# A change to a kernel

A Trainium2 kernel in raw Bass. Each change is traced through the code before it is run; then its result is given, and at the end why.

## The inputs

From the reference program:

~~~python
D_MODEL = 1024
BATCH = 1
SEQ = 256
DEPTH = 2
GRID_W = 64
CTX_LEN = 256
EPS = 1e-6
M_HEADS = 4
M_DH = D_MODEL // M_HEADS
M_WIDTH = M_HEADS * M_DH
M_CHUNK = 128
A_HEADS = 8
A_DH = D_MODEL // (2 * A_HEADS)
A_WIDTH = A_HEADS * 2 * A_DH
Q_BLOCK = 128
ROPE_BASE = 10000.0
H_WIDTH = D_MODEL
H_EMB = 33
H_FFN = 64
H_DECAY_MIN_PCT = 0.3
H_DECAY_MAX_PCT = 1.5
SHORT_CONV = 3
N_EXPERTS = 32
N_GROUPS = 4
TOPK_GROUPS = 1
TOP_K = 2
D_EXPERT = 512
MOE_BLOCK = 128
IN_SPLITS = (M_WIDTH, M_WIDTH, M_WIDTH, M_WIDTH, 4 * M_HEADS,
             A_WIDTH, A_WIDTH, A_WIDTH,
             H_WIDTH, H_WIDTH, H_WIDTH,
             3 * D_MODEL)
D_IN = sum(IN_SPLITS)
kernel_name = 'hybrid_mlstm_diffattn_hyena_moe_dit'
~~~

The reference program's inputs, by name, type and shape:

~~~text
x: float32 [1, 256, 1024]
c: float32 [1, 1024]
ctx: float32 [1, 256, 1024]
c_ctx: float32 [1024]
mod_w: float32 [2, 1024, 6144]
mod_b: float32 [2, 6144]
norm1_g: float32 [2, 1024]
norm2_g: float32 [2, 1024]
w_in: float32 [2, 1024, 13328]
merge_b: float32 [2, 3072]
m_conv_w: float32 [2, 3, 2048]
m_conv_b: float32 [2, 2048]
m_gate_b: float32 [2, 16]
m_norm_g: float32 [2, 256]
a_qnorm_g: float32 [2, 64]
a_knorm_g: float32 [2, 64]
a_lambda: float32 [2, 4, 64]
a_subln_g: float32 [2, 128]
h_conv_w: float32 [2, 3, 3072]
h_conv_b: float32 [2, 3072]
h_ffn_w1: float32 [2, 33, 64]
h_ffn_b1: float32 [2, 64]
h_ffn_w2: float32 [2, 64, 64]
h_ffn_b2: float32 [2, 64]
h_ffn_w3: float32 [2, 64, 2048]
h_freq: float32 [2, 64]
h_decay: float32 [2, 2048]
h_bias: float32 [2, 1024]
w_br_m: float32 [2, 1024, 1024]
w_br_a: float32 [2, 1024, 1024]
w_br_h: float32 [2, 1024, 1024]
w_out: float32 [2, 1024, 1024]
router_w: float32 [1024, 32]
router_b: float32 [32]
e_w1: float32 [2, 32, 1024, 512]
e_w3: float32 [2, 32, 1024, 512]
e_w2: float32 [2, 32, 512, 1024]
~~~

## The kernel

This version passes the check below. Parts that the changes do not touch are left out, as marked.

~~~python
import math
from contextlib import ExitStack, contextmanager
import numpy as np
import concourse.bass as bass
from concourse import mybir
P = 128
D = 1024
KC = D // P
SEQ = 256
NTOK = 2 * SEQ
DEPTH = 2
EPS = 1e-6
M_HEADS, M_DH = 4, 256
A_HEADS, A_DH = 8, 64
# ... lines 15 to 19 left out
SORTED = TOP_K * NTOK
# ... lines 21 to 30 left out
C_N1, C_N2, C_MB = 0, 8, 16
# ... lines 32 to 35 left out
N_COLS = 217
SH1, SC1, G1, SH2, SC2, G2 = (8 * i for i in range(6))
def pairs(eng, n, body):
    with eng.Fori(0, n // 2) as i:
        for s in range(2):
            body(i * 2 + s, s)
def prefetch(sp, n, load, free, early, tile_in):
    for s in range(2):
        early.hand_over(sp, s, tile_in[s])
    with sp.Fori(0, n // 2 - 1) as i:
        for s in range(2):
            free(i * 2 + s)
            load(i * 2 + (s + 2), s)
class Early:
    def __init__(self, nc, n):
        self.sems = [nc.alloc_semaphore(f"early_in{i}") for i in range(n)]
        self.counts = [0] * n
    def issue(self, sp, i, dst, src):
        sp.dma_start(dst, src).then_inc(self.sems[i], 16)
        self.counts[i] += 16
# ... lines 56 to 61 stand in the diff
    def then(self, ins):
        ins.then_inc(self.sem, 1)
        self.n += 1
    def wait(self):
        self.eng.wait_ge(self.sem, self.base + self.n)
class Core:
    def __init__(self, A):
        self.A = A
@contextmanager
def stage(nc, *names):
    sems = [nc.alloc_semaphore(name) for name in names]
    yield sems
    for s in sems:
        nc.sync.sem_clear(s)
    nc.all_engine_barrier()
    for s in sems:
        nc.release_semaphore(s)
def accumulate(pe, out, lhs, rhs, n):
    for k in range(n):
        last = pe.matmul(out, lhs(k), rhs(k), start=(k == 0), stop=(k == n - 1))
    return last
# ... lines 83 to 89 left out
def split_accumulate(pe, out, lhs, rhs, n, before=None):
# ... lines 91 to 95 left out
        pe.matmul(out, l_lo, r_hi, start=False, stop=False)
        last = pe.matmul(out, l_hi, r_lo, start=False, stop=(k == n - 1))
    return last
def hyena_tile(K, l, u, s):
    return K.ring(s), K.A["d_wh"][l, bass.ds(u, 1)].rearrange("a p n -> p (a n)")
def merge_tile(K, l, branch, u, s):
    return K.ring(s, KC * 256), K.A["d_wm"][l, branch, bass.ds(u, 1)].rearrange("a p n -> p (a n)")
def out_tile(K, l, u, s):
    return K.ring(s, KC * 256), K.A["d_wo"][l, bass.ds(u, 1)].rearrange("a p n -> p (a n)")
def attention_tile(K, l, u, s):
# ... lines 106 to 196 stand in the diff
    nt = ns * SEQ
    with stage(nc, "meaned", "rooted", "rstd_done", "scaled", "normed") as (
            meaned, rooted, rstd_done, scaled, normed), nc.Block() as block:
        total = K.ps[:, 4, t0:NTOK]
        rstd = K.f(198, NTOK)[:, t0:NTOK]
        @block.scalar
        def _(act):
            act.wait_ge(meaned, 1)
            act.activation(rstd, rstd, ACT.Sqrt).then_inc(rooted, 1)
            for k in range(KC):
                act.wait_ge(scaled, k + 1)
                for s in range(2 - ns, 2):
                    t = slice(s * SEQ, s * SEQ + SEQ)
                    act.activation(K.H[:, k, t], K.H[:, k, t], ACT.Identity, scale=K.gain[:, l, half, k, s:s + 1],
                                   bias=K.mod[:, 48 * l + SH2 + k, s:s + 1]).then_inc(normed, 1)
            act.wait_ge(normed, KC * ns)
        @block.vector
        def _(v):
            v.tensor_scalar(rstd, total, 1.0 / D, EPS, ALU.mult, ALU.add).then_inc(meaned, 1)
            v.wait_ge(rooted, 1)
            v.reciprocal(rstd, rstd).then_inc(rstd_done, 1)
            v.wait_ge(rstd_done, 1)
            for k in range(KC):
                v.tensor_tensor(K.H[:, k, t0:], K.X[:, k, t0:], rstd, ALU.mult).then_inc(scaled, 1)
def filter_consts(K, l):
    A = K.A
    return [(K.f(180, SEQ)[0:H_EMB, :], A["d_zT"]), (K.f(181, H_FFN)[0:H_EMB, :], A["d_fw1"][l]),
            (K.f(181.25, H_FFN)[0:H_FFN, :], A["d_fw2"][l]), (K.f(181.5, 2), A["d_negt"]),
# ... lines 225 to 239 stand in the diff
        turns_i = K.i(121, SEQ)[0:H_FFN, :]
        turns = K.f(122, SEQ)[0:H_FFN, :]
        hid = [K.f(123, SEQ)[0:H_FFN, :], K.f(124, SEQ)[0:H_FFN, :]]
        hid_all, w3_all = K.f(124, SEQ), K.f(182, 2 * D)
        fix = K.f(125, SEQ)[0:H_FFN, :]
        decay = [K.f(126, 512), K.f(128, 512)]
        taps = K.f(130, 2 * 2 * D).rearrange("p (t n) -> p t n", t=2)
# ... lines 247 to 271 stand in the diff
                    if q >= 4:
# ... lines 273 to 278 stand in the diff
                    last = pe.matmul(K.ps[:, 6 - c // 4, c % 4 * P:c % 4 * P + P], taps2[:, q // 2, (q % 2) * D + c * P:(q % 2) * D + c * P + P],
                                     K.ones, start=(q == 0), stop=(q == 3))
            last.then_inc(taps_summed, 1)
            pe.wait_ge(rn_step, 5)
            pe.wait_ge(meaned, 1)
            for q in range(8):
                cs, ft, half = q // 4, q // 2 % 2, q % 2
                bank = (0, 1, 2, 3, 4, 5, 7, 6)[q]
                last = accumulate(pe, K.ps[:, bank, :], lambda t: K.dft[:, cs, t, ft * P:ft * P + P],
                                  lambda t: sums[:, t, cs * D + half * 512:cs * D + half * 512 + 512], 2)
                last.then_inc(spectra_done, 1)
# ... lines 290 to 296 stand in the diff
                v.wait_ge(layer_done, i + 1)
                ch.then(v.tensor_scalar(arg, K.ps[0:H_FFN, i, 0:SEQ], K.cols[0:H_FFN, l, b:b + 1],
                                        K.cols[0:H_FFN, l, C_FREQ:C_FREQ + 1], ALU.add, ALU.mult))
                ch.wait()
                ch.then(v.tensor_scalar(turns_i, arg, 1.0 / (2 * math.pi), None, ALU.mult))
                ch.wait()
                ch.then(v.tensor_copy(turns, turns_i))
                ch.wait()
                for part in (two_pi_hi, two_pi_lo):
                    ch.then(v.scalar_tensor_tensor(out=arg, in0=turns, scalar=-part, in1=arg, op0=ALU.mult, op1=ALU.add))
                    ch.wait()
                for op, bound, turn in ((ALU.is_gt, math.pi, -2 * math.pi), (ALU.is_lt, -math.pi, 2 * math.pi)):
                    ch.then(v.tensor_scalar(fix, arg, bound, turn, op, ALU.mult))
                    ch.wait()
                    ch.then(v.tensor_tensor(arg, arg, fix, ALU.add))
# ... lines 312 to 322 stand in the diff
            for q in range(8):
                v.wait_ge(decay_done, q + 1)
# ... lines 325 to 330 stand in the diff
            for i in range(2):
                v.tensor_scalar(K.rn[:, 4 * i:4 * i + 4], K.ps[:, 6 - i, :].rearrange("p (c n) -> p c n", n=P)[:, :, 0], EPS, None,
                                ALU.add).then_inc(rn_step, 1)
            v.memset(taps[0:1, 0, D:2 * D], 0.0).then_inc(rn_step, 1)
            v.wait_ge(rn_step, 3)
            v.tensor_tensor(sums[:, :, 0:D], taps[:, :, 0:D], taps[:, :, D:2 * D], ALU.add).then_inc(rn_step, 1)
            v.tensor_tensor(sums[:, :, D:2 * D], taps[:, :, 0:D], taps[:, :, D:2 * D], ALU.subtract).then_inc(rn_step, 1)
            v.wait_ge(acts, 5)
            v.reciprocal(K.rn, K.rn).then_inc(rn_step, 1)
            for k in range(KC):
                v.wait_ge(h_rounded, k + 1)
                remainder(v, K.Hlo[:, k, :], raw[:, k, :], K.Hhi[:, k, :]).then_inc(h_split, 1)
            v.wait_ge(rn_step, 6)
# ... lines 344 to 354 stand in the diff
            for q in range(8):
                if q >= 2:
                    act.wait_ge(taps_made, q - 1)
                act.activation(decay[q % 2], delta[:, (q % 4) * 512:(q % 4) * 512 + 512], ACT.Exp,
                               scale=neg_t[:, q // 4:q // 4 + 1]).then_inc(decay_done, 1)
            act.wait_ge(taps_made, 8)
            for q in range(4):
                act.activation(taps2[:, q // 2, (q % 2) * D:(q % 2) * D + D], taps[:, q // 2, (q % 2) * D:(q % 2) * D + D],
                               ACT.Square).then_inc(acts, 1)
# ... lines 364 to 380 left out
            for q in range(8):
                cs, ft, half = q // 4, q // 2 % 2, q % 2
# ... lines 383 to 387 left out
def stage_hyena(nc, K, l):
    t0, ns = spans(l)
    nt = ns * SEQ
    names = ("tile_in0", "tile_in1", "tile_used", "projected", "centred", "convolved", "z_ready", "z_turned",
             "z_copied", "analysed", "mixed", "synthesised", "descaled", "unit_out", "chain", "w_rounded", "w_split")
    with stage(nc, *names) as (tile_in0, tile_in1, tile_used, projected, centred, convolved, z_ready, z_turned,
                               z_copied, analysed, mixed, synthesised, descaled, unit_out, chain, w_rounded,
                               w_split), nc.Block() as block:
        tile_in = [tile_in0, tile_in1]
# ... lines 397 to 417 left out
        def _(sp):
            def load(u, s):
                sp.dma_start(*hyena_tile(K, l, u, s)).then_inc(tile_in[s], 16)
            prefetch(sp, KC, load, lambda u: sp.wait_ge(w_split, u * 3 + 3), K.early, tile_in)
            for s in range(2):
                sp.wait_ge(w_split, (KC - 2 + s) * 3 + 3)
                K.early.issue(sp, s, *merge_tile(K, l, 2, s, s))
# ... lines 425 to 474 left out
        def _(act):
# ... lines 476 to 483 left out
            def unit(u, s, more=True):
# ... lines 485 to 508 left out
        def _(v):
# ... lines 510 to 516 left out
            def unit(u, s, more=True):
                ch = Chain(v, chain, u * CHAIN)
                for j, out in enumerate((x0[s], x1, vv)):
                    src, dst = seqs(projection(j, s)), seqs(out)
# ... lines 521 to 546 left out
                ch.wait()
# ... lines 548 to 550 left out
            with v.Fori(0, KC // 2 - 1) as i:
                for s in range(2):
                    unit(i * 2 + s, s)
            for s in range(2):
                unit(KC - 2 + s, s, more=False)
# ... lines 556 to 565 stand in the diff
        th = [K.f(104 + 2 * s, nt) for s in range(2)]
        @block.sync
# ... lines 568 to 573 stand in the diff
            prefetch(sp, KC, load, lambda u: sp.wait_ge(w_split, u + 1), K.early, tile_in)
            for s in range(2):
                sp.wait_ge(w_split, KC - 1 + s)
                if branch != 1:
                    K.early.issue(sp, s, *(attention_tile if branch == 2 else out_tile)(K, l, s, s))
        @block.tensor
        def _(pe):
            pe.sem_inc(merged, 2)
            def unit(u, s, split_now=False):
                w_hi, w_lo = W[s]
                pe.wait_ge(w_split, u + 1)
                pe.wait_ge(merged, u + 1)
                split_accumulate(pe, K.ps[:, 2 * s, 0:nt], lambda k: (w_hi[:, k, P:], w_lo[:, k, P:]),
                                 lambda k: (K.Hhi[:, k, t0:], K.Hlo[:, k, t0:]), KC).then_inc(projected, 1)
                split_accumulate(pe, K.ps[:, 2 * s + 1, 0:nt], lambda k: (w_hi[:, k, 0:P], w_lo[:, k, 0:P]),
                                 lambda k: (y_hi[:, k, t0:], y_lo[:, k, t0:]), KC,
                                 (lambda k: pe.wait_ge(y_split, k + 1)) if split_now else None).then_inc(projected, 1)
# ... lines 591 to 596 left out
        def _(act):
            def weights(u, s):
                act.wait_ge(tile_in[s], (u - s) * 8 + 16)
                round_off(act, W[s][0], raw[s]).then_inc(w_rounded, 1)
            weights(0, 0)
# ... lines 602 to 607 stand in the diff
                act.activation(th[s], K.ps[:, 2 * s, 0:nt], ACT.Tanh, scale=0.5,
                               bias=K.half_mb[:, l, bass.ds(u + 8 * branch, 1)]).then_inc(tanh_done, 1)
                if more:
                    act.wait_ge(projected, u * 2 + 2)
                    weights(u + 2, s)
# ... lines 613 to 618 left out
        def _(v):
            def weights(u, s):
                v.wait_ge(w_rounded, u + 1)
                remainder(v, W[s][1], raw[s], W[s][0]).then_inc(w_split, 1)
            weights(0, 0)
            for k in range(KC):
# ... lines 625 to 632 stand in the diff
                                       op1=ALU.mult).then_inc(gated, 1)
                if more:
                    weights(u + 2, s)
                v.wait_ge(gated, u + 1)
                if first:
                    v.tensor_scalar(y, th[s], 0.5, None, ALU.mult).then_inc(merged, 1)
# ... lines 639 to 649 stand in the diff
    nt = ns * SEQ
    with stage(nc, "tile_in0", "tile_in1", "projected", "added", "squared", "summed", "w_rounded", "w_split", "y_rounded",
               "y_split") as (tile_in0, tile_in1, projected, added, squared, summed, w_rounded, w_split, y_rounded,
                              y_split), nc.Block() as block:
        tile_in = [tile_in0, tile_in1]
# ... lines 655 to 658 left out
        def _(sp):
            def load(u, s):
                sp.dma_start(*out_tile(K, l, u, s)).then_inc(tile_in[s], 16)
            prefetch(sp, KC // 2, load, lambda u: sp.wait_ge(w_split, u + 1), K.early, tile_in)
            for dst, src in moe_consts(K, l):
                K.early.issue(sp, 3, dst, src)
            for n, (dst, src) in enumerate(expert_tiles(K, l, 0, 0)):
                K.early.issue(sp, n // 2, dst, src)
# ... lines 667 to 725 left out
def stage_attention(nc, K, l):
    t0, ns = spans(l)
# ... lines 728 to 731 left out
    names = ("consts_in", "tile_in0", "tile_in1", "lam_step", "lam_sum", "q_projected", "k_projected", "v_projected",
             "squared", "v_copied", "summed", "rooted", "normed", "rotated", "roped", "scored", "maxed", "exped",
             "weighted", "turned", "copied", "mixed", "o_squared", "o_summed", "o_rooted", "unit_out", "chain", "acts",
             "q_split", "zeroed", "root_logs", "o_logs", "w_rounded", "w_split", "vt_copied", "v_turned")
    with stage(nc, *names) as (consts_in, tile_in0, tile_in1, lam_step, lam_sum, q_projected, k_projected, v_projected,
# ... lines 737 to 739 left out
        tile_in = [tile_in0, tile_in1]
# ... lines 741 to 753 left out
        st = K.f(134, 8 * nq).rearrange("p (n k c) -> p n k c", k=4, c=2)
# ... lines 755 to 763 left out
        def _(sp):
            sp.dma_start(rope, K.A["d_rope"]).then_inc(consts_in, 16)
            def load(u, s):
                sp.dma_start(*attention_tile(K, l, u, s)).then_inc(tile_in[s], 16)
            prefetch(sp, KC, load, lambda u: sp.wait_ge(w_split, u * 3 + 3), K.early, tile_in)
            for s in range(2):
                sp.wait_ge(w_split, (KC - 2 + s) * 3 + 3)
                K.early.issue(sp, s, *merge_tile(K, l, 1, s, s))
            sp.wait_ge(consts_in, 16)
        @block.tensor
        def _(pe):
# ... lines 775 to 782 left out
            def products(j, t, ks):
# ... lines 784 to 972 left out
        def _(v):
# ... lines 974 to 997 left out
            def unit(u, s, first=False, then=True):
# ... lines 999 to 1047 left out
            unit(KC - 3, 1)
            unit(KC - 2, 0, then=False)
            unit(KC - 1, 1, then=False)
# ... lines 1051 to 1057 stand in the diff
    with stage(nc, *names) as (weights_in, masks_in, projected, biased, logged, acts, scanned, turned, spread,
                               copied, w_rounded, w_split), nc.Block() as block:
        wg = K.f(196, KC * P).rearrange("p (k c) -> p k c", k=KC)
        wg_hi, wg_lo = halves(K, 170, 174, KC * P, KC)
        sel = K.f(124, 8 * P).rearrange("p (r m) -> p r m", r=8)
# ... lines 1063 to 1065 left out
        B, A, M, E, zero = (K.f(114 + 2 * i, NTOK)[0:36, :] for i in range(5))
        M_all = K.f(118, NTOK)
        @block.sync
# ... lines 1069 to 1077 stand in the diff
            split_accumulate(pe, K.ps[:, 0, :], lambda k: (wg_hi[:, k, :], wg_lo[:, k, :]),
                             lambda k: (K.Hhi[:, k, :], K.Hlo[:, k, :]), KC).then_inc(projected, 1)
            pe.wait_ge(scanned, 9)
            pe.wait_ge(acts, 3)
            for j, rows in enumerate((A, E)):
                for t in range(4):
                    last = pe.transpose(K.ps[:, 1, (j * 4 + t) * 36:(j * 4 + t) * 36 + 36], rows[:, t * P:t * P + P],
                                        K.ident[0:36, 0:36])
            last.then_inc(turned, 1)
# ... lines 1087 to 1092 stand in the diff
            act.preload_act_table_set(LN_EXP)
            act.wait_ge(weights_in, 16)
            round_off(act, wg_hi, wg).then_inc(w_rounded, 1)
            act.wait_ge(biased, 3)
            act.activation(mag[64:100, :], mag[64:100, :], ACT.Exp, scale=-1.0).then_inc(acts, 1)
# ... lines 1098 to 1100 left out
            act.activation(E, E, ACT.Exp, scale=-1.0).then_inc(acts, 1)
            for r in range(8):
                act.wait_ge(spread, r + 1)
                act.activation(K.neg_m[:, r, :], K.ps[:, 2 + r % 4, :], ACT.Copy).then_inc(copied, 1)
            act.wait_ge(copied, 8)
        @block.vector
        def _(v):
# ... lines 1108 to 1143 left out
            cols = K.ps[:, 1, 0:288].rearrange("p (j t r) -> p j t r", j=2, t=4)
            v.tensor_copy(K.gate_cols, cols).then_inc(logged, 1)
            v.wait_ge(logged, 5)
def stage_mlstm(nc, K, l):
    t0, ns = spans(l)
    nt = ns * SEQ
    tiles = list(range(4 - 2 * ns, 4))
# ... lines 1151 to 1153 left out
    with stage(nc, *names) as (raw_in0, raw_in1, w_rounded, w_split, qk_projected, centred, tapped, tanhed, qk_ready, v_projected,
# ... lines 1155 to 1163 left out
        first = [t0, t0, 0, 0]
        th = K.f(194, NTOK)
# ... lines 1166 to 1180 left out
        def _(sp):
            for n in range(2):
                K.early.hand_over(sp, n, raw_in[n])
            for n in range(2, TOTAL // 2):
                sp.wait_ge(w_split, 2 * n - 2)
                sp.dma_start(*mlstm_tile(K, l, n)).then_inc(raw_in[n % 2], 16)
        @block.tensor
        def _(pe):
# ... lines 1189 to 1221 left out
            def mix(h):
                for n, (t, d) in enumerate(outs):
# ... lines 1224 to 1227 left out
                    src = sources(t, d)
# ... lines 1229 to 1397 left out
    t0, ns = spans(l)
    tiles = list(range(4 - 2 * ns, 4))
# ... lines 1400 to 1405 left out
        def _(sp):
            for s in range(2):
                K.early.issue(sp, s, *merge_tile(K, l, 0, s, s))
        @block.scalar
        def _(act):
            for i, t in enumerate(tiles):
                for h in range(M_HEADS):
                    last = act.activation(junk, K.hs[:, t, h, :], ACT.Square, accum_out=sums[:, i, h:h + 1])
                    last.then_inc(squared, 1)
                    act.wait_ge(squared, i * M_HEADS + h + 1)
            act.wait_ge(root_step, 1)
            act.activation(sums, sums, ACT.Sqrt).then_inc(rooted, 1)
        @block.tensor
        def _(pe):
            for c in range(KC):
                pe.wait_ge(scaled, nt * (c // 2 + 1))
                if c >= 2:
                    pe.wait_ge(unit_out, c - 1)
                for i, t in enumerate(tiles):
                    last = pe.transpose(K.ps[:, c % 2, i * P:i * P + P], K.hs[:, t, c // 2, c % 2 * P:c % 2 * P + P], K.ident)
                last.then_inc(turned, 1)
# ... lines 1427 to 1452 left out
def stage_moe(nc, K, l):
    t0, ns = spans(l)
    nt = ns * SEQ
    T = nt // P
    A = TOP_K * nt
    SC = A // P
    S = SLOT if ns == 2 else SLOT // 2
# ... lines 1460 to 1467 left out
    with stage(nc, *names) as (consts_in, w2_in0, w2_in1, logits, exped, routed, counted, h_turned,
# ... lines 1469 to 1477 left out
        th = [K.f(28 + 2 * s, 4 * S) for s in range(2)]
# ... lines 1479 to 1522 left out
            def _(sp):
                K.early.hand_over(sp, 3, consts_in)
                K.early.hand_over(sp, 0, raw_in0)
                for p in range(1, 4):
                    sp.sem_inc(raw_in[p], 16)
                K.early.hand_over(sp, 1, w2_in0)
# ... lines 1529 to 1658 left out
            def _(sp):
                n = number(sp)
                with sp.Fori(0, n_over) as b:
                    with sp.If(n > b):
                        e = sp.value_load(ints[0:1, bass.ds(b + OVER_E, 1)], min_val=0, max_val=N_EXP - 1)
                        sp.wait_ge(o_down, b)
                        for dst, src in expert_tiles(K, l, e, 1):
                            sp.dma_start(dst, src).then_inc(o_in, 16)
# ... lines 1667 to 2011 left out
        with nc.Block() as block:
# ... lines 2013 to 2015 left out
            half = K.f(168, A)
            slot_iota = K.f(32, A)
            @block.sync
            def _(sp):
                sp.dma_start(slot_iota, K.A["d_slots"][:, 0:A]).then_inc(consts_in, 16)
                if l + 1 < DEPTH:
                    for dst, src in filter_consts(K, l + 1):
                        K.early.issue(sp, 3, dst, src)
# ... lines 2024 to 2065 left out
            def _(act):
                for n in range(2 * SC):
                    act.wait_ge(y_turned, n + 1)
                    act.activation(ytok[:, n // 2, n % 2 * 512:n % 2 * 512 + 512], K.ps[:, n % 2, :], ACT.Copy).then_inc(y_copied, 1)
                for c in range(SC):
                    act.wait_ge(pt_turned, c + 1)
                    act.activation(pt[:, c, :], K.ps[:, 2 + c % 2, 0:nt], ACT.Copy).then_inc(pt_copied, 1)
# ... lines 2073 to 2075 left out
        def _(sp):
            sp.dma_start(K.A["outT"], K.X[:, :, SEQ:]).then_inc(result_out, 16)
            sp.wait_ge(result_out, 16)
def build(nc, A):
    K = Core(A)
    with ExitStack() as ctx:
        sb = lambda n, s, d=F32: ctx.enter_context(nc.sbuf_tensor(n, s, d))
# ... lines 2083 to 2085 left out
        def place(kib, n):
            at = int(kib * 256)
# ... lines 2088 to 2093 left out
        K.f, K.r = place, rounded_at
        K.i = lambda kib, n: place(kib, n).bitcast(I32)
        K.ring = lambda s, n=3072: place(64 + 12 * s, n)
        chunked = lambda kib: K.f(kib, KC * NTOK).rearrange("p (k t) -> p k t", k=KC)
        K.X, K.H, K.Y, K.YB = chunked(0), chunked(16), chunked(32), chunked(48)
        K.dft = K.f(172, 4 * 2 * SEQ).rearrange("p (c t n) -> p c t n", c=4, t=2)
        K.spec = K.f(180, 2 * 2 * D).rearrange("p (c f n) -> p c f n", c=2, f=2)
        K.neg_m = K.f(132, 8 * NTOK).rearrange("p (r t) -> p r t", r=8)
        K.gate_cols = K.f(148, 2 * 4 * 36).rearrange("p (j t r) -> p j t r", j=2, t=4)
        K.masks = K.f(150, 2 * 2 * SEQ).rearrange("p (d b t) -> p d b t", d=2, b=2)
        K.hs = K.f(154, 4 * D).rearrange("p (t h c) -> p t h c", t=4, h=M_HEADS)
        K.og = K.YB
        K.Hhi, K.Hlo = (K.r(kib, KC * NTOK).rearrange("p (k t) -> p k t", k=KC) for kib in (16, 88))
        ident = sb("ident", [P, P]); K.ident = ident[:, :]
        ones = sb("ones", [P, P]); K.ones = ones[:, :]
        group64 = sb("group64", [P, P]); K.group64 = group64[:, :]
        rot = sb("rot", [P, P]); K.rot = rot[:, :]
        before = sb("before", [P, P]); K.before = before[:, :]
        iota = sb("iota", [P, 32]); K.iota = iota[:, :]
        cols = sb("cols", [P, DEPTH * N_COLS]); K.cols = cols[:, :].rearrange("p (l n) -> p l n", l=DEPTH)
        mod = sb("mod", [P, DEPTH * 48 * 2]); K.mod = mod[:, :].rearrange("p (j s) -> p j s", s=2)
# ... lines 2115 to 2120 stand in the diff
        ints = sb("ints", [1, 96], I32); K.ints = ints[:, :]
        lam4 = sb("lam4", [A_DH, DEPTH * 4]); K.lam4 = lam4[:, :].rearrange("p (l n) -> p l n", l=DEPTH)
# ... lines 2123 to 2129 stand in the diff
            stage_merge(nc, K, l, 2, first=True)
            stage_attention(nc, K, l)
            stage_merge(nc, K, l, 1, first=False)
# ... lines 2133 to 2141 left out
def tables():
# ... lines 2143 to 2145 left out
    tiles = lambda a: a.reshape(2, P, SEQ).transpose(1, 0, 2)
# ... lines 2147 to 2162 left out
    out["slots"] = np.tile(np.arange(SORTED, dtype=f), (P, 1))
# ... lines 2164 to 2174 left out
    sel = np.zeros((P, 8, P), f)
# ... lines 2176 to 2179 left out
def lay_out(inp):
    g = {k: np.asarray(v) for k, v in inp.items()}
    f = np.float32
    A = {"d_" + k: v for k, v in tables().items()}
    chan = lambda a: a.reshape(KC, P, -1).transpose(1, 0, 2)
    A["xT"] = chan(np.concatenate([g["ctx"][0], g["x"][0]], 0).T)
# ... lines 2186 to 2192 stand in the diff
        c[:, C_N1:C_N1 + 8] = g["norm1_g"][l].reshape(-1, P).T
        c[:, C_N2:C_N2 + 8] = g["norm2_g"][l].reshape(-1, P).T
        c[:, C_MB:C_MB + 24] = g["merge_b"][l].reshape(-1, P).T
# ... lines 2196 to 2207 left out
        for row, src in ((0, 0), (32, 8), (64, 4), (96, 12)):
# ... lines 2209 to 2236 left out
        A[name] = g[name].reshape(DEPTH, N_EXP, chunks, P, -1).transpose(0, 1, 3, 2, 4).reshape(DEPTH, N_EXP, P, -1)
# ... lines 2238 to 2251 left out
~~~

## The check

Each version is built for the chip and then run in the instruction-level simulator with its race detector on. The run must end, and the outputs must be finite and agree with the reference within bounds. A version can fail by a data race, a semaphore race, a deadlock, NaN or inf, wrong values, a read of memory that it has not written, or a refusal by the build. The simulator fills memory that was never written with NaN and refuses most reads of bytes that still belong to an earlier tile.

## Change 1, to the kernel above

~~~diff
--- before.py
+++ after.py
@@ -56,6 +56,15 @@
     def hand_over(self, sp, i, sem):
         sp.wait_ge(self.sems[i], self.counts[i])
         sp.sem_inc(sem, 16)
+class Transfers:
+    def __init__(self, nc, name, n):
+        self.sems = [nc.alloc_semaphore(f"{name}{i}") for i in range(n)]
+        self.counts = [0] * n
+    def issue(self, sp, i, dst, src):
+        sp.dma_start(dst, src).then_inc(self.sems[i], 16)
+        self.counts[i] += 16
+    def wait(self, eng, i):
+        eng.wait_ge(self.sems[i], self.counts[i])
 class Chain:
     def __init__(self, eng, sem, base=0):
         self.eng, self.sem, self.base, self.n = eng, sem, base, 0
@@ -106,91 +115,44 @@
     return K.ring(s), K.A["d_wa"][l, bass.ds(u, 1)].rearrange("a p n -> p (a n)")
 def mlstm_tile(K, l, n):
     return K.f(64 + 8 * (n % 2), 2048), K.A["d_wml"][l, n // 4:n // 4 + 1, :, n % 4 * 2048:n % 4 * 2048 + 2048].rearrange("a p n -> p (a n)")
-def mod_tile(K, u, s):
-    return K.ring(s) if s < 3 else K.f(48, 3072), K.A["d_modw"][bass.ds(u, 1)].rearrange("a p n -> p (a n)")
+FIRST_TILES, FIRST_CH, COPIES = 4, 4, 16
+def first_mod_tile(K, u):
+    return K.f((32, 104, 88, 48)[u], KC * FIRST_CH * P), K.A["d_modfirst"][u:u + 1].rearrange("a p n -> p (a n)")
+def later_mod_tile(K, n, s):
+    return K.f(108 + 8 * s, 2 * D), K.A["d_modlater"][bass.ds(n, 1)].rearrange("a p n -> p (a n)")
 def spans(l):
     return (0, 2) if l < DEPTH - 1 else (SEQ, 1)
-def stage_modulation(nc, K):
-    WIDE = 48
-    SLOTS = 4
-    names = ["cond_in", "constants_in", "ones_set", "tanh_done", "silu_done", "projected", "copied", "mod_done"] + [f"tile_in{s}" for s in range(SLOTS)]
-    with stage(nc, *names) as (cond_in, constants_in, ones_set, tanh_done, silu_done, projected, copied, mod_done, *tile_in), nc.Block() as block:
-        cT = K.f(60, KC * 2).rearrange("p (k s) -> p k s", s=2)
-        th = K.f(60.25, KC * 2).rearrange("p (k s) -> p k s", s=2)
-        modb = K.f(60.5, 96)
-        sil = K.f(61, KC * 2 * WIDE).rearrange("p (k n) -> p k n", k=KC)
-        slots = [mod_tile(K, 0, s)[0] for s in range(SLOTS)]
-        n_tiles = DEPTH * 16
-        CH = 3
+def stage_constants(nc, K):
+    names = ("constants_in", "ones_set")
+    with stage(nc, *names) as (constants_in, ones_set), nc.Block() as block:
         @block.sync
         def _(sp):
-            sp.dma_start(cT, K.A["cT"]).then_inc(cond_in, 16)
-            sp.dma_start(modb, K.A["d_modb"]).then_inc(cond_in, 16)
-            def load(u, s):
-                sp.dma_start(*mod_tile(K, u, s)).then_inc(tile_in[s], 16)
-            for s in range(SLOTS):
-                load(s, s)
-            constants = [(K.X[:, :, :], K.A["xT"]), (K.ident, K.A["d_ident"]), (K.group64, K.A["d_group64"]),
+            K.first.issue(sp, 0, K.f(163, KC * 2), K.A["cT"])
+            for dst, src in filter_consts(K, 0)[:4]:
+                K.early.issue(sp, 3, dst, src)
+            sp.dma_start(K.cols, K.A["d_cols"]).then_inc(constants_in, 16)
+            sp.dma_start(K.modb, K.A["d_modb"]).then_inc(constants_in, 16)
+            K.first.issue(sp, 1, *first_mod_tile(K, 0))
+            K.first.issue(sp, 5, K.X[:, :, :], K.A["xT"])
+            K.first.issue(sp, 2, *first_mod_tile(K, 1))
+            for dst, src in filter_consts(K, 0)[4:]:
+                K.early.issue(sp, 3, dst, src)
+            for u in range(2, FIRST_TILES):
+                K.first.issue(sp, 1 + u, *first_mod_tile(K, u))
+            constants = [(K.ident, K.A["d_ident"]), (K.group64, K.A["d_group64"]),
                          (K.rot, K.A["d_rot"]), (K.before, K.A["d_before"]), (K.iota, K.A["d_iota"]),
-                         (K.cols, K.A["d_cols"]), (K.lam4, K.A["d_lam4"]), (K.pidx, K.A["d_pidx"])]
+                         (K.lam4, K.A["d_lam4"]), (K.pidx, K.A["d_pidx"])]
             for dst, src in constants:
-                sp.dma_start(dst, src).then_inc(constants_in, 16)
-            with sp.Fori(0, n_tiles // SLOTS - 1) as i:
-                for s in range(SLOTS):
-                    sp.wait_ge(projected, i * SLOTS + (s + 1))
-                    load(i * SLOTS + (s + SLOTS), s)
-            for dst, src in filter_consts(K, 0):
-                K.early.issue(sp, 3, dst, src)
-            sp.wait_ge(constants_in, 16 * len(constants))
-        @block.scalar
-        def _(act):
-            act.wait_ge(cond_in, 32)
-            act.activation(th, cT, ACT.Tanh, scale=0.5).then_inc(tanh_done, 1)
+                K.first.issue(sp, 6, dst, src)
+            sp.wait_ge(constants_in, 32)
         @block.vector
         def _(v):
-            v.wait_ge(tanh_done, 1)
-            v.scalar_tensor_tensor(out=th, in0=th, scalar=1.0, in1=cT, op0=ALU.add, op1=ALU.mult).then_inc(silu_done, 1)
-            v.wait_ge(silu_done, 1)
-            v.tensor_scalar(sil.rearrange("p k (s n) -> p (k s) n", s=2),
-                            th.rearrange("p k (s a) -> p (k s) a", a=1).to_broadcast([P, 2 * KC, WIDE]), 0.5, None,
-                            ALU.mult).then_inc(silu_done, 1)
             v.memset(K.ones, 1.0).then_inc(ones_set, 1)
-            v.memset(K.half_mb, 0.0).then_inc(ones_set, 1)
             v.memset(K.eps, EPS).then_inc(ones_set, 1)
-            def tile(u, s):
-                v.wait_ge(projected, u + 1)
-                v.tensor_copy(K.mod[:, bass.ds(u * CH, CH), :],
-                              K.ps[:, s, 0:CH * 2 * WIDE].rearrange("p (j s n) -> p j s n", s=2, n=WIDE)[:, :, :, 0]).then_inc(copied, 1)
-            pairs(v, n_tiles, tile)
-            v.wait_ge(ones_set, 3)
-            v.wait_ge(constants_in, 16 * 9)
+            v.wait_ge(constants_in, 32)
             for l in range(DEPTH):
                 v.tensor_scalar(K.half_mb[:, l, :], K.cols[:, l, C_MB:C_MB + 24], 0.5, None, ALU.mult).then_inc(ones_set, 1)
-            v.wait_ge(copied, n_tiles + 2)
-            for s in range(2):
-                v.tensor_tensor(K.mod[:, :, s], K.mod[:, :, s], modb, ALU.add).then_inc(mod_done, 1)
-            v.wait_ge(mod_done, 2)
-            for l in range(DEPTH):
-                for i, (sc, g) in enumerate(((SC1, C_N1), (SC2, C_N2))):
-                    for s in range(2):
-                        v.scalar_tensor_tensor(out=K.gain[:, l, i, :, s], in0=K.mod[:, 48 * l + sc:48 * l + sc + KC, s],
-                                               scalar=1.0, in1=K.cols[:, l, g:g + KC], op0=ALU.add,
-                                               op1=ALU.mult).then_inc(mod_done, 1)
-            v.wait_ge(mod_done, 2 + 4 * DEPTH)
-        @block.tensor
-        def _(pe):
-            pe.wait_ge(silu_done, 2)
-            pe.sem_inc(copied, 2)
-            with pe.Fori(0, n_tiles // SLOTS) as i:
-                for s in range(SLOTS):
-                    u = i * SLOTS + s
-                    pe.wait_ge(tile_in[s], i * 16 + 16)
-                    pe.wait_ge(copied, u + 1)
-                    w = slots[s].rearrange("p (k c) -> p k c", k=KC)
-                    for c in range(CH):
-                        last = accumulate(pe, K.ps[:, s % 2, c * 2 * WIDE:(c + 1) * 2 * WIDE],
-                                          lambda k: w[:, k, c * P:c * P + P], lambda k: sil[:, k, :], KC)
-                    last.then_inc(projected, 1)
+            v.wait_ge(ones_set, 2 + DEPTH)
 def stage_norm2(nc, K, l):
     half = 1
     t0, ns = spans(l)
@@ -225,15 +187,16 @@
             (K.f(182, 2 * D)[0:H_FFN, :], A["d_fw3"][l]), (K.f(190, 2 * D), A["d_delta"][l]),
             (K.dft, A["d_dft"])]
 def stage_norm_filter(nc, K, l):
-    names = ("consts_in", "layer_done", "sin_in", "sin_done", "decay_done", "taps_made", "taps_summed", "rn_step",
+    first = l == 0
+    names = ("consts_in", "late_consts_in", "tanh_done", "silu_done", "modulated", "mod_step", "layer_done", "sin_in", "sin_done", "decay_done", "taps_made", "taps_summed", "rn_step",
              "spectra_done", "copied", "chain", "acts", "hidden", "padded", "x_squared", "x_summed", "meaned", "rooted", "rstd_done",
              "scaled", "h_done", "h_rounded", "h_split")
-    with stage(nc, *names) as (consts_in, layer_done, sin_in, sin_done, decay_done, taps_made, taps_summed, rn_step,
+    with stage(nc, *names) as (consts_in, late_consts_in, tanh_done, silu_done, modulated, mod_step, layer_done, sin_in, sin_done, decay_done, taps_made, taps_summed, rn_step,
                                spectra_done, copied, chain, acts, hidden, padded, x_squared, x_summed, meaned, rooted, rstd_done,
                                scaled, h_done, h_rounded, h_split), nc.Block() as block:
         raw = K.YB
         zT, w1, w2, neg_t, w3, delta, _ = (dst for dst, _ in filter_consts(K, l))
-        delta_step = 10
+        delta_step = 19 if first else 10
         total = K.ps[:, 7, :]
         rstd = K.f(198, NTOK)
         arg = K.f(120, SEQ)[0:H_FFN, :]
@@ -247,25 +210,54 @@
         taps2 = K.f(146, 2 * 2 * D).rearrange("p (t n) -> p t n", t=2)
         sums = K.f(146, 2 * 2 * D).rearrange("p (t n) -> p t n", t=2)
         two_pi_hi = 6.28125
+        cT, th = (K.f(kib, KC * 2).rearrange("p (k s) -> p k s", s=2) for kib in (163, 163.25))
+        sil = K.f(164, KC * 2 * COPIES).rearrange("p (k n) -> p k n", k=KC)
+        mod_out = K.ps[:, 6, :].rearrange("p (c n) -> p c n", n=2 * COPIES)
         two_pi_lo = 2 * math.pi - two_pi_hi
         @block.sync
         def _(sp):
             for s in range(2):
                 K.early.issue(sp, s, *hyena_tile(K, l, s, s))
-            K.early.hand_over(sp, 3, consts_in)
+            if first:
+                sp.wait_ge(K.early.sems[3], 64)
+                sp.sem_inc(consts_in, 16)
+                K.early.hand_over(sp, 3, late_consts_in)
+                K.first.wait(sp, 6)
+            else:
+                K.early.hand_over(sp, 3, consts_in)
+                sp.sem_inc(late_consts_in, 16)
             sp.wait_ge(consts_in, 16)
+            sp.wait_ge(late_consts_in, 16)
         @block.tensor
         def _(pe):
+            def modulate(u):
+                K.first.wait(pe, 1 + u)
+                w = first_mod_tile(K, u)[0].rearrange("p (k c) -> p k c", k=KC)
+                for c in range(FIRST_CH):
+                    last = accumulate(pe, mod_out[:, u * FIRST_CH + c, :], lambda k: w[:, k, c * P:c * P + P],
+                                      lambda k: sil[:, k, :], KC)
+                last.then_inc(modulated, 1)
             pe.wait_ge(consts_in, 16)
             pe.matmul(K.ps[0:H_FFN, 0, 0:SEQ], w1, zT, start=True, stop=True).then_inc(layer_done, 1)
-            for k in range(KC):
-                pe.wait_ge(x_squared, k + 1)
-                last = pe.matmul(total, K.ones, K.H[:, k, :], start=(k == 0), stop=(k == KC - 1))
-            last.then_inc(x_summed, 1)
+            if first:
+                pe.wait_ge(silu_done, 2)
+                modulate(0)
+            else:
+                for k in range(KC):
+                    pe.wait_ge(x_squared, k + 1)
+                    last = pe.matmul(total, K.ones, K.H[:, k, :], start=(k == 0), stop=(k == KC - 1))
+                last.then_inc(x_summed, 1)
             pe.wait_ge(sin_done, 1)
             pe.matmul(K.ps[0:H_FFN, 1, 0:SEQ], w2, hid[0], start=True, stop=True).then_inc(layer_done, 1)
+            if first:
+                for k in range(KC):
+                    pe.wait_ge(x_squared, k + 1)
+                    last = pe.matmul(total, K.ones, K.H[:, k, :], start=(k == 0), stop=(k == KC - 1))
+                last.then_inc(x_summed, 1)
+                modulate(1)
             pe.wait_ge(sin_done, 2)
             pe.wait_ge(padded, 2)
+            pe.wait_ge(late_consts_in, 16)
             for tt in range(2):
                 for n in range(4):
                     q = 4 * tt + n
@@ -273,6 +265,10 @@
                         pe.wait_ge(taps_made, q - 3)
                     t, c = slice(tt * P, tt * P + P), slice(n * 512, n * 512 + 512)
                     pe.matmul(K.ps[:, 2 + q % 4, :], hid_all[:, t], w3_all[:, c], start=True, stop=True).then_inc(hidden, 1)
+            if first:
+                modulate(2)
+                modulate(3)
+                pe.wait_ge(mod_step, 1)
             pe.wait_ge(acts, 4)
             for c in range(KC):
                 for q in range(4):
@@ -290,7 +286,13 @@
         @block.vector
         def _(v):
             ch = Chain(v, chain)
-            v.wait_ge(consts_in, 16)
+            if first:
+                v.wait_ge(tanh_done, 1)
+                v.scalar_tensor_tensor(out=th, in0=th, scalar=1.0, in1=cT, op0=ALU.add, op1=ALU.mult).then_inc(silu_done, 1)
+                v.wait_ge(silu_done, 1)
+                v.tensor_scalar(sil.rearrange("p k (s n) -> p (k s) n", s=2),
+                                th.rearrange("p k (s a) -> p (k s) a", a=1).to_broadcast([P, 2 * KC, COPIES]), 0.5, None,
+                                ALU.mult).then_inc(silu_done, 1)
             v.memset(hid_all[H_FFN:, :], 0.0).then_inc(padded, 1)
             v.memset(w3_all[H_FFN:, :], 0.0).then_inc(padded, 1)
             for i, b in enumerate((C_FB1, C_FB2)):
@@ -312,11 +314,17 @@
                     ch.wait()
                 v.tensor_scalar(arg, arg, 3.1415925, -3.1415925, ALU.min, ALU.max).then_inc(sin_in, 1)
                 if i == 0:
-                    v.wait_ge(x_summed, 1)
-                    v.tensor_scalar(rstd, total, 1.0 / D, EPS, ALU.mult, ALU.add).then_inc(meaned, 1)
-                    v.scalar_tensor_tensor(out=delta, in0=delta, scalar=-1.0, in1=delta, op0=ALU.mult, op1=ALU.max).then_inc(chain, 1)
-                    ch.n += 1
+                    if not first:
+                        v.wait_ge(x_summed, 1)
+                        v.tensor_scalar(rstd, total, 1.0 / D, EPS, ALU.mult, ALU.add).then_inc(meaned, 1)
+                        v.scalar_tensor_tensor(out=delta, in0=delta, scalar=-1.0, in1=delta, op0=ALU.mult, op1=ALU.max).then_inc(chain, 1)
+                        ch.n += 1
                     v.wait_ge(sin_done, 1)
+            if first:
+                v.wait_ge(late_consts_in, 16)
+                v.scalar_tensor_tensor(out=delta, in0=delta, scalar=-1.0, in1=delta, op0=ALU.mult, op1=ALU.max).then_inc(chain, 1)
+                v.wait_ge(x_summed, 1)
+                v.tensor_scalar(rstd, total, 1.0 / D, EPS, ALU.mult, ALU.add).then_inc(meaned, 1)
             v.wait_ge(rooted, 1)
             v.reciprocal(rstd, rstd).then_inc(rstd_done, 1)
             v.wait_ge(rstd_done, 1)
@@ -325,6 +333,17 @@
                 v.wait_ge(hidden, q + 1)
                 v.tensor_tensor(taps[:, q // 4, (q % 4) * 512:(q % 4) * 512 + 512], K.ps[:, 2 + q % 4, :], decay[q % 2],
                                 ALU.mult).then_inc(taps_made, 1)
+            if first:
+                v.wait_ge(modulated, FIRST_TILES)
+                v.tensor_copy(K.mod[:, SH1:SC1 + KC, :], K.ps[:, 6, :].rearrange("p (c s n) -> p c s n", s=2, n=COPIES)[:, :, :, 0]).then_inc(mod_step, 1)
+                v.wait_ge(mod_step, 1)
+                for s in range(2):
+                    v.tensor_tensor(K.mod[:, SH1:SC1 + KC, s], K.mod[:, SH1:SC1 + KC, s], K.modb[:, SH1:SC1 + KC], ALU.add).then_inc(mod_step, 1)
+                v.wait_ge(mod_step, 3)
+                for s in range(2):
+                    v.scalar_tensor_tensor(out=K.gain[:, 0, 0, :, s], in0=K.mod[:, SC1:SC1 + KC, s], scalar=1.0,
+                                           in1=K.cols[:, 0, C_N1:C_N1 + KC], op0=ALU.add, op1=ALU.mult).then_inc(mod_step, 1)
+                v.wait_ge(mod_step, 5)
             for k in range(KC):
                 v.tensor_tensor(raw[:, k, :], K.X[:, k, :], rstd, ALU.mult).then_inc(scaled, 1)
             v.wait_ge(taps_summed, 1)
@@ -344,11 +363,20 @@
             v.wait_ge(h_split, KC)
         @block.scalar
         def _(act):
-            for k in range(KC):
-                act.activation(K.H[:, k, :], K.X[:, k, :], ACT.Square).then_inc(x_squared, 1)
+            def square():
+                for k in range(KC):
+                    act.activation(K.H[:, k, :], K.X[:, k, :], ACT.Square).then_inc(x_squared, 1)
+            if first:
+                K.first.wait(act, 0)
+                act.activation(th, cT, ACT.Tanh, scale=0.5).then_inc(tanh_done, 1)
+            else:
+                square()
             for i in range(2):
                 act.wait_ge(sin_in, i + 1)
                 act.activation(hid[i], arg, ACT.Sin).then_inc(sin_done, 1)
+                if first and i == 0:
+                    K.first.wait(act, 5)
+                    square()
             act.wait_ge(meaned, 1)
             act.activation(rstd, rstd, ACT.Sqrt).then_inc(rooted, 1)
             act.wait_ge(chain, delta_step)
@@ -556,10 +584,17 @@
 def stage_merge(nc, K, l, branch, first):
     t0, ns = spans(l)
     nt = ns * SEQ
-    with stage(nc, "tile_in0", "tile_in1", "w_rounded", "w_split", "y_rounded", "y_split", "projected", "tanh_done", "gated",
-               "merged") as (tile_in0, tile_in1, w_rounded, w_split, y_rounded, y_split, projected, tanh_done, gated,
-                             merged), nc.Block() as block:
+    order = {2: 0, 1: 1, 0: 2}[branch]
+    with stage(nc, "tile_in0", "tile_in1", "cond_in", "cond_tanh", "cond_ready", "mod_in0", "mod_in1", "modulated", "mod_step", "w_rounded", "w_split", "y_rounded", "y_split", "projected", "tanh_done", "gated",
+               "merged") as (tile_in0, tile_in1, cond_in, cond_tanh, cond_ready, mod_in0, mod_in1, modulated, mod_step, w_rounded,
+                             w_split, y_rounded, y_split, projected, tanh_done, gated, merged), nc.Block() as block:
         tile_in = [tile_in0, tile_in1]
+        mod_in = [mod_in0, mod_in1]
+        streams = list(range(2 - ns, 2))
+        cond = K.f(124, ns * D).rearrange("p (s n) -> p s n", s=ns)
+        cond_th = K.ps[:, 4:4 + 2 * ns, :].rearrange("p (s b) n -> p s (b n)", s=ns)
+        mod_tiles = KC if l == 0 or order < 2 else 0
+        mod_from = order * KC + 24 * l
         raw = [K.ring(s, KC * 256).rearrange("p (k c) -> p k c", k=KC) for s in range(2)]
         W = [halves(K, 164 + 16 * s, 172 + 16 * s, KC * 256, KC) for s in range(2)]
         y_hi, y_lo = halves(K, 132, 148, KC * NTOK, KC)
@@ -568,6 +603,13 @@
         def _(sp):
             def load(u, s):
                 sp.dma_start(*merge_tile(K, l, branch, u, s)).then_inc(tile_in[s], 16)
+                if mod_tiles:
+                    sp.wait_ge(modulated, u + (1 - 2))
+                    sp.dma_start(*later_mod_tile(K, u + mod_from, s)).then_inc(mod_in[s], 16)
+            if mod_tiles:
+                sp.dma_start(cond, K.A["d_cond"][:, streams[0]:, :]).then_inc(cond_in, 16)
+                for s in range(2):
+                    sp.dma_start(*later_mod_tile(K, mod_from + s, s)).then_inc(mod_in[s], 16)
             if branch == 1:
                 for dst, src in gate_consts(K, l):
                     K.early.issue(sp, 3, dst, src)
@@ -602,6 +644,9 @@
             for k in range(KC):
                 round_off(act, y_hi[:, k, t0:], K.YB[:, k, t0:]).then_inc(y_rounded, 1)
             weights(1, 1)
+            if mod_tiles:
+                act.wait_ge(cond_in, 16)
+                act.activation(cond_th, cond, ACT.Tanh, scale=0.5).then_inc(cond_tanh, 1)
             def unit(u, s, more=True):
                 act.wait_ge(projected, u * 2 + 1)
                 act.wait_ge(merged, u + 1)
@@ -625,8 +670,21 @@
                 v.wait_ge(y_rounded, k + 1)
                 remainder(v, y_lo[:, k, t0:], K.YB[:, k, t0:], y_hi[:, k, t0:]).then_inc(y_split, 1)
             weights(1, 1)
+            if mod_tiles:
+                v.wait_ge(cond_tanh, 1)
+                v.scalar_tensor_tensor(out=cond, in0=cond_th, scalar=1.0, in1=cond, op0=ALU.add, op1=ALU.mult).then_inc(cond_ready, 1)
+                v.wait_ge(cond_ready, 1)
+            def modulate(u, s):
+                v.wait_ge(mod_in[s], u // 2 * 16 + 16)
+                w = later_mod_tile(K, 0, s)[0].rearrange("p (c n) -> p c n", c=2)
+                for c in range(2):
+                    for i, st in enumerate(streams):
+                        last = v.scalar_tensor_tensor(out=K.ps[:, 4 + 2 * i:6 + 2 * i, :].rearrange("p b n -> p (b n)"), in0=w[:, c, :],
+                                                      scalar=0.5, in1=cond[:, i, :], op0=ALU.mult, op1=ALU.mult,
+                                                      accum_out=K.mod[:, G1 + 2 * (mod_from + u) + c, st:st + 1])
+                last.then_inc(modulated, 1)
             def unit(u, s, more=True):
-                y = K.Y[:, bass.ds(u, 1), t0:].rearrange("p a t -> p (a t)")
+                y = K.Y[:, u:u + 1, t0:].rearrange("p a t -> p (a t)")
                 v.wait_ge(tanh_done, u + 1)
                 v.wait_ge(projected, u * 2 + 2)
                 v.scalar_tensor_tensor(out=th[s], in0=th[s], scalar=1.0, in1=K.ps[:, 2 * s + 1, 0:nt], op0=ALU.add,
@@ -639,11 +697,24 @@
                 else:
                     v.scalar_tensor_tensor(out=y, in0=th[s], scalar=0.5, in1=y, op0=ALU.mult,
                                            op1=ALU.add).then_inc(merged, 1)
-            with v.Fori(0, KC // 2 - 1) as i:
-                for s in range(2):
-                    unit(i * 2 + s, s)
-            for s in range(2):
-                unit(KC - 2 + s, s, more=False)
+                if mod_tiles:
+                    modulate(u, s)
+            for u in range(KC):
+                unit(u, u % 2, more=u < KC - 2)
+            if (l, branch) in ((0, 0), (1, 1)):
+                v.wait_ge(modulated, KC)
+                at = slice(G1, 48 + G1) if l == 0 else slice(48 + G1, 96)
+                gains = ((0, 1, SC2, C_N2), (1, 0, SC1, C_N1)) if l == 0 else ((1, 1, SC2, C_N2),)
+                for st in streams:
+                    v.tensor_tensor(K.mod[:, at, st], K.mod[:, at, st], K.modb[:, at], ALU.add).then_inc(mod_step, 1)
+                v.wait_ge(mod_step, ns)
+                for gl, half, sc, g in gains:
+                    for st in streams:
+                        v.scalar_tensor_tensor(out=K.gain[:, gl, half, :, st], in0=K.mod[:, 48 * gl + sc:48 * gl + sc + KC, st], scalar=1.0,
+                                               in1=K.cols[:, gl, g:g + KC], op0=ALU.add, op1=ALU.mult).then_inc(mod_step, 1)
+                v.wait_ge(mod_step, ns + ns * len(gains))
+            if mod_tiles:
+                v.wait_ge(modulated, KC)
             v.wait_ge(merged, KC + 2)
 def stage_out(nc, K, l):
     t0, ns = spans(l)
@@ -1051,7 +1122,7 @@
             output(KC - 1)
             v.wait_ge(unit_out, KC)
 def gate_consts(K, l):
-    return [(K.f(196, KC * P), K.A["d_wg"][l]), (K.f(124, 8 * P).rearrange("p (r m) -> p r m", r=8), K.A["d_sel"])]
+    return [(K.f(196, KC * P), K.A["d_wg"][l])]
 def stage_gates(nc, K, l):
     names = ("weights_in", "masks_in", "projected", "biased", "logged", "acts", "scanned", "turned", "spread", "copied",
              "w_rounded", "w_split")
@@ -1069,9 +1140,10 @@
         def _(sp):
             for n in range(2):
                 K.early.issue(sp, n, *mlstm_tile(K, l, n))
+            sp.dma_start(sel, K.A["d_sel"]).then_inc(masks_in, 16)
             sp.dma_start(K.masks, K.A["d_masks"]).then_inc(masks_in, 16)
             K.early.hand_over(sp, 3, weights_in)
-            sp.wait_ge(masks_in, 16)
+            sp.wait_ge(masks_in, 32)
         @block.tensor
         def _(pe):
             pe.wait_ge(w_split, 1)
@@ -1087,6 +1159,8 @@
             for r in range(8):
                 if r >= 4:
                     pe.wait_ge(copied, r - 3)
+                if r == 0:
+                    pe.wait_ge(masks_in, 32)
                 pe.matmul(K.ps[:, 2 + r % 4, :], sel[:, r, :], M_all, start=True, stop=True).then_inc(spread, 1)
         @block.scalar
         def _(act):
@@ -2115,6 +2189,7 @@
         gain = sb("gain", [P, DEPTH * 2 * KC * 2]); K.gain = gain[:, :].rearrange("p (l h k s) -> p l h k s", l=DEPTH, h=2, s=2)
         hmb = sb("half_mb", [P, DEPTH * 24]); K.half_mb = hmb[:, :].rearrange("p (l n) -> p l n", l=DEPTH)
         rn = sb("rn", [P, KC]); K.rn = rn[:, :]
+        modb = sb("modb", [P, DEPTH * 48]); K.modb = modb[:, :]
         eps = sb("eps", [P, 1]); K.eps = eps[:, :]
         pidx = sb("pidx", [P, 1]); K.pidx = pidx[:, :]
         route = sb("route", [P, 16]); K.route = route[:, :]
@@ -2123,7 +2198,8 @@
         ps = ctx.enter_context(nc.psum_tensor("ps", [P, 8, 512], F32))
         K.ps = ps[:, :, :]
         K.early = Early(nc, 4)
-        stage_modulation(nc, K)
+        K.first = Transfers(nc, "first_in", 7)
+        stage_constants(nc, K)
         for l in range(DEPTH):
             stage_norm_filter(nc, K, l)
             stage_hyena(nc, K, l)
@@ -2186,7 +2262,9 @@
     A["cT"] = chan(np.stack([g["c_ctx"], g["c"][0]], 1))
     A["d_modb"] = g["mod_b"].reshape(DEPTH * 48, P).T
     tiles = lambda w, c: w.reshape(KC, P, -1, c * P).transpose(2, 1, 0, 3).reshape(-1, P, KC * c * P)
-    A["d_modw"] = np.concatenate([tiles(g["mod_w"][l], 3) for l in range(DEPTH)])
+    A["d_modfirst"] = tiles(g["mod_w"][0], FIRST_CH)[:FIRST_TILES]
+    A["d_modlater"] = g["mod_w"].transpose(0, 2, 1).reshape(DEPTH * 48, P, D)[G1:].reshape(-1, 2, P, D).transpose(0, 2, 1, 3).reshape(-1, P, 2 * D)
+    A["d_cond"] = np.broadcast_to(np.stack([g["c_ctx"], g["c"][0]]), (P, 2, D))
     cols = np.zeros((DEPTH, P, N_COLS), f)
     for l in range(DEPTH):
         c = cols[l]
~~~

### Trace

1. The diff, hunk by hunk.
- `Transfers`: semaphores outside any stage, with `wait` at the full count.
- `first_mod_tile`: 16 KiB each at 32, 104, 88 and 48. `later_mod_tile`: 8 KiB at 108 and 116.
- `stage_modulation` becomes `stage_constants`, which issues cT, the filter constants on `K.early` semaphore 3, cols and modb, four first tiles, X, and the rest.
- `stage_norm_filter` gains tanh, silu and modulation in bank 6, `late_consts_in`, `mod_step`, and new places for `total`, `delta` and the squares.
- `stage_merge` gains cond at 124, PSUM banks 4 to 7, `mod_in`, `modulated`, and the bias and gains.
- `sel` is loaded in the gates stage. modb is a new SBUF tensor. Host arrays change.

2. Constants stage. `ones_set` gets 1 + 1 + 2 increments and the wait is `2 + DEPTH` = 4. `half_mb` loses its memset, but two writes of 24 columns cover all 48. cols and modb together give 32, and both sp and v wait for 32. `K.first` 0 to 6 carry cT, four tiles, X and seven constants. Slot 6 is waited for at 7 × 16 by sp in the next stage. Each count is complete.

3. Space in the first norm stage. The tiles hold 32–48, 104–120, 88–104 and 48–64. `arg` starts at 120, taps at 130, taps2 fills 146–162, and cT, th and sil lie at 163–165. The filter constants run from 172 to 198, and the early hyena tiles hold 64–88. `raw` is YB, tile 3's slot, and its write follows `v.wait_ge(modulated, FIRST_TILES)`. Hlo at 88 is later still. No overlap.

4. The handover of the constants. `filter_consts` has seven entries: zT, fw1, fw2, negt, then fw3, delta, dft. Both `filter_consts(K, 0)[:4]` and `[4:]` are issued by `K.early.issue(sp, 3, dst, src)`, so all seven transfers increment the one semaphore by 16, to 112. Between the two groups sp issues other DMAs and waits for none of the first four.

5. The reader is `sp.wait_ge(K.early.sems[3], 64)` followed by `sp.sem_inc(consts_in, 16)`. Does 64 mean that the first four have landed? The sp program before it waits only on `constants_in` 32 (cols, modb) and the stage barrier. Neither concerns semaphore 3, so transfers 5 to 7 may be in flight or finished when the wait is met. For example three complete small loads (48) plus 16 from fw3 give 64, without the increment of fw2 or negt.

6. Does being issued on one queue help? The Trainium skill's DMA page says completion is not FIFO per issuing engine, and warns that two DMAs in flight sharing one semaphore can satisfy a wait before the earlier one has fully landed. That is exactly this pattern. Different increments can meet the wait at 64. PE then reads `w1` and `zT` after `consts_in`. The later `hand_over(sp, 3, late_consts_in)` waits for the full 112, which is sound, but comes after `consts_in` was granted. Every other partial scheme printed keeps one transfer in flight per semaphore (`tile_in[s]`) or waits for the total. The fault stands.

7. Chain count. Each layer chains 1 + 1 + 1 + 2 + 4 = 9 operations. With `first`, 18 precede delta, which makes 19 = `delta_step`. Otherwise delta is the tenth. Both agree.

8. Vector without `consts_in`. Its first constant-dependent work follows `layer_done`, which follows PE's wait. The memset of `w3_all[H_FFN:]` touches other partitions than the load. `delta` follows `late_consts_in` for layer 0; for layer 1 one handover covers all.

9. Bank 6. PE writes it in `modulate` 0 to 3, v copies it as `mod_step` 1, and PE waits for `mod_step` 1 before the tap sums. Banks 2 to 5 serve hidden, 7 the total. v reaches `modulated` 4 after eight taps, which need only hidden products that PE issues earlier. No cycle.

10. Merge loads. Load u waits `modulated >= u - 1`, and slot s was last read by unit u − 2, whose increment gives u − 1. u = 2 needs 1, u = 7 needs 6. Could it hang? The merge tile u is sent before that wait, so `weights(u)` in unit u − 2 can finish and then run modulate(u − 2). It proceeds.

11. Merge coverage. Tiles are 0–23 in layer 0 and 24–39 in layer 1, covering chunks 16 to 95. The bias slices 16:64 and 64:96 match. Layer 1 fills only stream 1; whether left-out lines read stream 0 there is not shown. Space: th 104–108, tiles 108–124, cond 124–132, `y_hi` from 132. `sel` at 124 would have collided, but now loads in gates and is waited for at 32.

12. PSUM scratch in merge. PE holds banks 0–3; act writes 4–7, and v follows `cond_tanh`. The vector instructions have fp32 outputs and at most one PSUM input, so they are legal. In `modulate`, c = 0 and c = 1 both write `K.ps[:, 4 + 2 * i:6 + 2 * i, :]` with no wait between. The mlstm norm waits on `squared` after each write of `junk`. A same-engine write-after-write may be reported as a data race here, though the Trainium skill states hazards for read-after-write only. This is possible, and it lies later in the run.

13. Weighing. The shared semaphore is met in layer 0's norm stage, before any merge. The detector should see that the wait at 64 can be met by increments of transfers 5 to 7. The scratch rewrite in merge is second and less certain. The forecast is a semaphore race on `K.early.sems[3]`.

Verdict before the run: it fails with a semaphore race (chance of passing: 14 in 100).

### Result

The version failed with a semaphore race.

~~~text
SemaphoreRace: SP (I-117) waits for semaphore $103 early_in3 >= 64, which can be met by SP (I-55) (incremented it to 16), SP (I-56) (incremented it to 32), SP (I-57) (incremented it to 48), SP (I-58) (incremented it to 64) and also by SP (I-58) (incremented it to 64), SP (I-64) (incremented it to 80), SP (I-65) (incremented it to 96), SP (I-66) (incremented it to 112): on hardware the wait may pass after either.
~~~

## Trying a fix

Steps 4 to 6 found this: `early_in3` is `K.early.sems[3]`, SP I-55 to I-58 are the `[:4]` transfers, and I-64 to I-66 are `[4:]`, reaching 112. The repair gives the first four their own semaphore, read at its total.

~~~diff
--- before.py
+++ after.py
@@ -130,5 +130,5 @@
             K.first.issue(sp, 0, K.f(163, KC * 2), K.A["cT"])
             for dst, src in filter_consts(K, 0)[:4]:
-                K.early.issue(sp, 3, dst, src)
+                K.first.issue(sp, 7, dst, src)
             sp.dma_start(K.cols, K.A["d_cols"]).then_inc(constants_in, 16)
             sp.dma_start(K.modb, K.A["d_modb"]).then_inc(constants_in, 16)
@@ -220,5 +220,5 @@
                 K.early.issue(sp, s, *hyena_tile(K, l, s, s))
             if first:
-                sp.wait_ge(K.early.sems[3], 64)
+                K.first.wait(sp, 7)
                 sp.sem_inc(consts_in, 16)
                 K.early.hand_over(sp, 3, late_consts_in)
@@ -2199,5 +2199,5 @@
         K.ps = ps[:, :, :]
         K.early = Early(nc, 4)
-        K.first = Transfers(nc, "first_in", 7)
+        K.first = Transfers(nc, "first_in", 8)
         stage_constants(nc, K)
         for l in range(DEPTH):
~~~

Slot 7 of `K.first` receives only four transfers and is read at 64, its total; `hand_over` then waits for 48, the total of the other three. One more semaphore is the only new demand. The larger risk was hidden: in `modulate` of the merge stage, c = 1 rewrites the PSUM scratch of c = 0 without a wait, which the detector may report as a data race. Chance of passing: 42 in 100.

The patched version failed with a data race.

~~~text
RaceCondition: Single-core race (core 0)
WRITE(ps) without proper synchronization with prior op WRITE(ps) which is DVE instruction #225, but this WRITE is only synchronized with DVE instructions through #222.
Prior Instruction I-2128 : DVE TensorScalarPtr wait:S[mod_in0]>=16 out=[dt.float32@ps_set+2048:[[4096, 128], [1, 1024]], dt.float32@mod_set+32:[[192, 128], [1, 1]]] in=[dt.float32@high_arena_set+1024:[[24576, 128], [1, 1024]], 0.5, dt.float32@high_arena_set+5120:[[24576, 128], [1, 1024]]] op0=AluOpType.mult reverse0=False op1=AluOpType.mult reverse1=False apply_transpose=False is_tensor_scalar_addr=False is_scalar_tensor_tensor=True is_tensor_tensor_scan=False negate_second_output=False 
[cut]
~~~

### A second try, on top of the first

The shared-count race is gone; a data race that it hid now shows. The prior write, I-2128 (DVE #225), waits on `mod_in0` and writes 1024 columns at `ps_set+2048`, bank 4: `modulate`, stream 0. The later write's instruction is cut off, but it is synchronized only through #222. `out=K.ps[:, 4 + 2 * i:6 + 2 * i, :]` does not depend on `c`, so c = 1 rewrites the banks of c = 0, and the next unit rewrites them again. Only the last of `2 * ns` writes increments `modulated`, and v waits for none before rewriting. The change added these lines. Each round needs a wait for all earlier rounds. Counting every write in `modulated` supplies it without another semaphore; the SP wait and both final waits must scale by `2 * ns`.

~~~diff
--- before.py
+++ after.py
@@ -605,5 +605,5 @@
                 sp.dma_start(*merge_tile(K, l, branch, u, s)).then_inc(tile_in[s], 16)
                 if mod_tiles:
-                    sp.wait_ge(modulated, u + (1 - 2))
+                    sp.wait_ge(modulated, u * (2 * ns) + (-2 * ns))
                     sp.dma_start(*later_mod_tile(K, u + mod_from, s)).then_inc(mod_in[s], 16)
             if mod_tiles:
@@ -679,9 +679,10 @@
                 w = later_mod_tile(K, 0, s)[0].rearrange("p (c n) -> p c n", c=2)
                 for c in range(2):
+                    if u + c:
+                        v.wait_ge(modulated, (2 * u + c) * ns)
                     for i, st in enumerate(streams):
-                        last = v.scalar_tensor_tensor(out=K.ps[:, 4 + 2 * i:6 + 2 * i, :].rearrange("p b n -> p (b n)"), in0=w[:, c, :],
+                        v.scalar_tensor_tensor(out=K.ps[:, 4 + 2 * i:6 + 2 * i, :].rearrange("p b n -> p (b n)"), in0=w[:, c, :],
                                                       scalar=0.5, in1=cond[:, i, :], op0=ALU.mult, op1=ALU.mult,
-                                                      accum_out=K.mod[:, G1 + 2 * (mod_from + u) + c, st:st + 1])
-                last.then_inc(modulated, 1)
+                                                      accum_out=K.mod[:, G1 + 2 * (mod_from + u) + c, st:st + 1]).then_inc(modulated, 1)
             def unit(u, s, more=True):
                 y = K.Y[:, u:u + 1, t0:].rearrange("p a t -> p (a t)")
@@ -703,5 +704,5 @@
                 unit(u, u % 2, more=u < KC - 2)
             if (l, branch) in ((0, 0), (1, 1)):
-                v.wait_ge(modulated, KC)
+                v.wait_ge(modulated, KC * 2 * ns)
                 at = slice(G1, 48 + G1) if l == 0 else slice(48 + G1, 96)
                 gains = ((0, 1, SC2, C_N2), (1, 0, SC1, C_N1)) if l == 0 else ((1, 1, SC2, C_N2),)
@@ -715,5 +716,5 @@
                 v.wait_ge(mod_step, ns + ns * len(gains))
             if mod_tiles:
-                v.wait_ge(modulated, KC)
+                v.wait_ge(modulated, KC * 2 * ns)
             v.wait_ge(merged, KC + 2)
 def stage_out(nc, K, l):
~~~

Before round c of unit u, v waits for `(2 * u + c) * ns`, every earlier scratch write, while the writes of one round use different banks. SP's load u waits for `(u - 1) * 2 * ns`, exactly units 0 to u - 2, so the slot is free. The final total is 32 with two streams and 16 with one. A deadlock is unlikely, since v waits only on its own earlier writes; a further fault in later stages remains possible. Chance of passing: 77 in 100.

The patched version passed the check.

The pass confirms full counts for both groups of constants and a wait before each scratch rewrite; the patched version was not run on a chip. Both reported faults are cured. With two streams the wait also covers the other stream's banks, which the rewrite does not need. The scaled final waits were not tested alone. In the second try, "v waits for none" holds only for c = 1 after c = 0 in one unit. Before `modulate`, unit u waits for `gated` at u + 1, and v issues that increment's instruction after the scratch writes of unit u - 1. The message counts a wait as covering the vector instructions through the one waited for, and #222 fits the `gated` write of unit 0. By that count the rewrite by the next unit was already ordered, and only the new wait at c = 1 was needed.

## Why change 1 failed

A wait below the total of a shared DMA semaphore proves that the counted group landed only if each increment it does not count is ordered after the wait, or after the counted increments. Here transfers 5 to 7 were ordered after neither. The Trainium skill's DMA page is the source: completion is not FIFO per issuing engine. Before the change `hand_over` waited on `self.counts[i]`, which no partial set reaches.

The second rule is the check's: two vector writes to the same PSUM bytes need a wait or an explicit drain that orders them, although one engine makes both. The matmuls in `accumulate` write the same bytes without one. Before the change these merge stages had no such scratch.

That a chip could be harmed by the first fault is not shown. For the second, the rewritten scratch is not read in the printed lines, and the sums go to separate columns of `K.mod`, so harm on a chip is not shown.

The trace in hindsight. The forecast was right, and steps 4 to 6 decided it. The alternative set in the message is four complete transfers; step 5's example is another such set. Step 12's doubt is now settled: with the first fault repaired, the scratch rewrite was reported as a data race, in a later stage as the step expected. Step 11 left the reading of stream 0 in layer 1 to left-out lines; the patched version passed with layer 1 filling only stream 1, so the check found no harm there. Step 9's "only" is false: each tap also waits for `decay_done`, though this closes no cycle. Step 12's "read-after-write only" is false too: two unordered TensorE writes from different row tiles of one tiling mode into one PSUM bank and quadrant are also a hazard.

To carry over. When a change splits a group of DMAs so that some are waited for earlier, check that each increment the earlier wait does not count is ordered after that wait or after the counted increments. If it is not, wait for the full count or give the group its own semaphore; issue order on the queue is not enough. Then check that a scratch output which the vector engine writes again is ordered by a wait or an explicit drain after the first write; a wait on a later compute instruction of that engine also serves.
